# A change to a kernel

A Trainium2 kernel in raw Bass. Each change is traced through the code before it is run; then its result is given, and at the end why.

## The inputs

From the reference program:

~~~python
D_MODEL = 1024
BATCH = 1
SEQ = 256
DEPTH = 2
GRID_W = 64
CTX_LEN = 256
N_BRANCH = 3
BRANCH_W = 1024
Q_BLOCK = 128
EPS = 1e-6
ROPE_BASE = 10000.0
NEG_INF = -1e30
MLA_HEADS = 8
MLA_NOPE = 64
MLA_ROPE = 32
MLA_V = 128
MLA_Q_RANK = 384
MLA_KV_RANK = 256
DIFF_HEADS = 8
DIFF_HD = 64
DIFF_V = 2 * DIFF_HD
SWA_HEADS = 16
SWA_KV_HEADS = 4
SWA_GROUP = SWA_HEADS // SWA_KV_HEADS
SWA_HD = 64
WINDOW = 128
IN_SPLITS = (MLA_Q_RANK, MLA_KV_RANK, MLA_ROPE,
             DIFF_HEADS * 2 * DIFF_HD, DIFF_HEADS * 2 * DIFF_HD, DIFF_HEADS * DIFF_V,
             SWA_HEADS * SWA_HD, SWA_KV_HEADS * SWA_HD, SWA_KV_HEADS * SWA_HD,
             N_BRANCH * BRANCH_W, N_BRANCH * D_MODEL)
D_IN = sum(IN_SPLITS)
DEPTH_2 = 4
N_MIXERS = 3
CHUNK = 128
A_WIDTH = 2 * D_MODEL
A_GROUPS = 8
A_GROUP_DIM = A_WIDTH // A_GROUPS
HEAD_DIM = 128
B_HEADS = D_MODEL // HEAD_DIM
B_PATTERNS = ((128, 1), (512, 4), (2048, 16))
N_B_GROUPS = len(B_PATTERNS)
B_WIDTH = B_HEADS * HEAD_DIM
def setup_inputs(seed=0):
    out = dict(first_inputs(seed))
    for name, value in second_inputs(seed + 1).items():
        if name != "x":
            out[name + "_2"] = value
    return out
def setup_inputs(seed=0):
    import zlib
    import numpy as np
    out = dict(_drawn_inputs(seed))
    spreads = {}
    factors = {'b_mod': 3.304,
     'norm_g': 3.666,
     'mla_q_norm': 8.0,
     'mla_kv_norm': 8.0,
     'diff_subln': 6.383,
     'swa_sink': 8.0,
     'b_q_gain_2': 5.345,
     'b_k_gain_2': 6.35}
    for name, (base, spread) in spreads.items():
        noise = np.random.default_rng([zlib.crc32(name.encode()), seed]).standard_normal(out[name].shape)
        drawn = base * np.exp(spread * noise) if base else spread * noise
        out[name] = __import__('jax').numpy.asarray(drawn.astype(out[name].dtype))
    for name, factor in factors.items():
        out[name] = (out[name] * factor).astype(out[name].dtype)
    return out
~~~

## The kernel

This version passes the check below. Parts that the changes do not touch are left out, as marked.

~~~python
import math
from contextlib import ExitStack
import concourse.bass as bass
import numpy as np
from concourse import mybir
F32 = mybir.dt.float32
F32R = mybir.dt.float32r
ALU = mybir.AluOpType
ACT = mybir.ActivationFunctionType
AX_X = mybir.AxisListType.X
P = 128
D = 1024
# ... lines 13 to 18 left out
QR, KVR, ROT, NOPE, MV, MH = 384, 256, 32, 64, 128, 8
MQ = NOPE + ROT
# ... lines 21 to 26 left out
NBG = 3
# ... lines 28 to 56 left out
class Signals:
    def __init__(self, nc, ctx, known):
        self.nc, self.ctx, self.known = nc, ctx, known
        self.sems, self.count, self.seen = {}, {}, {}
# ... lines 61 to 64 left out
    def up(self, name, key=None):
        self.count[name] = self.count.get(name, 0) + 1
        self.seen[name, key] = (name, self.count[name])
        return self.sem(name), 1
    def same(self, name, key, other):
        self.seen[name, key] = (other, self.count[other])
    def emptying(self, name, key, job):
        self.seen[name, key] = ("emptied", job)
    def at(self, name, key=None):
        if not self.known:
            return self.sem(name), 1
        other, value = self.known[name, key]
        if other == "emptied":
            return self.emptied(value)
        return self.sem(other), value
    def nth(self, name, n):
        return self.sem(name), n
# ... lines 82 to 100 left out
        self.at = []
# ... lines 102 to 302 left out
C_PART = {"q": ("qc", slice(0, QR), 0), "kv": ("kvc", slice(QR, QR + KVR), 4)}
# ... lines 304 to 306 left out
SCALE = {0: MQ ** -0.5, 1: DHD ** -0.5, 2: SD ** -0.5, 3: P ** -0.5}
# ... lines 308 to 310 left out
def qk_parts(u):
    if u.kind == "mla_q":
        return MQ, 4
    return P, 4
def program(nc, dram, out, known):
    ctx = ExitStack()
    with ctx:
        S = Signals(nc, ctx, known)
# ... lines 319 to 327 left out
        X_AT = top[0]
# ... lines 329 to 341 left out
        R = top[0]
# ... lines 343 to 345 left out
        QH = place("q_high", [P, 8, 512], F32R, at=R)
        KH = place("k_high", [P, 8, 512], F32R, at=R + K16)
# ... lines 348 to 350 left out
        KL_X = place("k_low_by_x", [P, 8, 512], F32R, at=X_AT)
        Q_PARTS = place("q_parts", [P, 4, 4, 2, P], F32R, at=R + 4 * K16)
        KL_Q = place("k_low_by_q", [P, 16, 256], F32R, at=R)
# ... lines 354 to 405 left out
        COND = place("cond", [P, KD, 2])
# ... lines 407 to 430 left out
        POOL = {"wide": (0, 1, 2, 3), "turn": (4, 5), "out": (6, 7), "turn4": (4, 5, 6, 7), "out_turned": (6,), "back": (7,)}
        def mod_sums(l, j):
            if SUMMED.index((l, j)) % 2 == 0:
                return PTS[:, 0:1024].rearrange("p (s n) -> p s n", s=2)
            return SUMS_X if (l, j) in ((0, 5), (1, 3)) else SUMS_V
        def stage(n):
            return STG[:, 512 * (n % 4):512 * (n % 4) + 512]
        def probs_at(r, i):
            return stage(i) if r == 1 else STG[:, 512 * ((i + 4) % 6):512 * ((i + 4) % 6) + 512]
        def turned_at(r, n):
            slot = n % PT_SLOTS[r]
            return PTS_V if slot == 3 else PTS[:, 512 * slot:512 * slot + 512]
        def spare(n):
            return STG[:, 2048 + 512 * (n % 2):2560 + 512 * (n % 2)]
        def ps(key):
            return banks[S.bank(key)[0]]
        def q_low(l, r, h, n, t):
            if l:
# ... lines 449 to 455 stand in the diff
                return KL_Q[rows, 4 * (h - 4):4 * (h - 4) + 4:2, :]
            return KL_X[rows, h, 0:nk]
        def k_low(l, r, h, n, cols):
            if r == 2:
                return KL_K[:, h:h + n, cols]
            if l == 0:
                return KL_X[:, h:h + n, cols]
            return KL_Y[:, h:h + n, cols] if h < 4 else KL_ACC[:, h - 4:h - 4 + n, cols]
        staged = [(s[1], t) for s in steps if s[0] == "gemm" and s[1].kind in
                  ("mla_q", "rope", "swa_k", "b_qk") for t in s[1].tiles]
        stage_no = {(u.key, t): n for n, (u, t) in enumerate(staged)}
        busy = [step for step in steps if step[0] not in ("modulation", "small")]
        before_norm = {before[1].key for before, step in zip(busy, busy[1:]) if before[0] == "gemm" and
                       step[0] in ("norm", "mla_norm")}
        def turns_inside(u):
            return len(u.chunks) >= 4
        part_of = {c: n for n, c in enumerate(to_split)}
# ... lines 473 to 475 left out
        def landed_before(c):
            same = [b for b in range(max(0, c - first), c) if landed_in[b] == landed_in[c]]
            return same[-1] if same else None
# ... lines 479 to 494 left out
        def left_high_low(left, k, t):
# ... lines 496 to 506 left out
            s = slice(P * t, P * t + P)
# ... lines 508 to 521 left out
        def by_part(part, t, half):
            return part[:, 4 * half:4 * half + 4, 256 + P * (t - 2):256 + P * (t - 2) + P]
# ... lines 524 to 562 left out
        def parted(u, t):
            l, cols = u.key[1], slice(P * t, P * t + P)
            if u.kind == "swa_k":
                return KH[:, 0:4, cols], k_low(l, 2, 0, 4, cols), None
            j = u.more["j"]
            if u.more["name"] == "dk":
                return KH[:, 4 * j:4 * j + 4, cols], k_low(l, 1, 4 * j, 4, cols), None
# ... lines 570 to 580 left out
        def _(sp):
            def rows(name, src, at, count, which):
                sp.dma_start(ROWS[at:at + count, which, :], src).then_inc(S.sem("cond_landed"), 16)
# ... lines 584 to 606 left out
            for j in range(2):
                cols = slice(512 * j, 512 * j + 512)
# ... lines 609 to 613 left out
        def _(pool):
            def load(dst, src, name):
                pool.dma_start(dst, src).then_inc(S.sem(name), 16)
            def rows(name, src, at, count, which):
                load(ROWS[at:at + count, which, :], src, "rows_landed")
            def mix_maps(l, qt):
                def weight(n, t, h):
                    pool.wait_ge(*S.emptied(("s", l, 1, t, h, 0)))
                    nc.gpsimd.tensor_scalar(CC[:, n % 4, 1:2], LS[:, t % 2, 0, h:h + 1], NLAM[:, l:l + 1], None,
                                            ALU.mult).then_inc(*S.up("map_weight", (l, t, h)))
                todo = items(l, 1, qt)
                weight(0, *todo[0])
                for n, (t, h) in enumerate(todo):
                    nk = P * len(key_tiles(t))
                    p0, p1 = stage(n)[:, 0:nk], spare(n)[:, 0:nk]
                    if n + 1 < len(todo):
                        weight(n + 1, *todo[n + 1])
                    pool.wait_ge(*S.at("map_scaled", (l, t, h)))
                    nc.gpsimd.tensor_tensor(p0, p0, p1, ALU.add).then_inc(*S.up("maps_mixed", (l, t, h)))
                    S.same("probs", (l, 1, t, h), "maps_mixed")
# ... lines 634 to 639 stand in the diff
                for h in range(4, MH) if l else ():
                    spread(mla_k_low(l, h, rows, 512), KL_X[rows, 0, :].rearrange("p (a c) -> p a c", a=2))
                n = 4 if l else 8
                spread(KL_X[rows, 1:n, :], KL_X[rows, 0:1, :].to_broadcast([ROT, n - 1, 512]))
            def part_queries(l, qt):
                todo = items(l, 0, qt)
                pool.wait_ge(*S.at("c_normed", (l, "q")))
                for i in range(0, len(todo), 2):
                    t, h = todo[i]
# ... lines 649 to 656 stand in the diff
            def sliding(l, qt):
                for t in qt:
                    for g in range(2):
                        hs = slice(8 * g, 8 * g + 8)
                        first = 8 * (2 * (t - qt[0]) + g) % NM_RING
                        pool.wait_ge(*S.at("neg_max", ("s", l, 2, t, 8 * g + 7, 0)))
                        if (t, g) >= (qt[0] + 2, 0):
                            pool.wait_ge(*S.at("sink_added", (l, t - 2, g)))
                        nc.gpsimd.tensor_tensor(ES[:, t % 2, hs], SINK[:, l, hs], NM[:, first:first + 8, 0],
                                                ALU.add).then_inc(*S.up("sink_moved", (l, t, g)))
            def load_window(l, qt):
                for t in qt:
                    for j in range(2):
                        pool.wait_ge(*S.emptied((("t", l, 1, j), t)))
                load(WINDOW, dram["k_swa_mask"].rearrange("t p f -> p t f"), "window_landed")
            rows("b_mod", dram["b_mod"].rearrange("l (k p) -> (l k) p", p=P), VEC["b_mod"], 48, 0)
            rows("norm_g", dram["norm_g"].rearrange("l (k p) -> (l k) p", p=P), VEC["norm_g"], 16, 0)
            rows("q_norm", dram["mla_q_norm"].rearrange("l (k p) -> (l k) p", p=P), VEC["q_norm"], 6, 0)
# ... lines 675 to 742 left out
        def _(pe):
# ... lines 744 to 749 left out
            def take(pool, key):
                b = POOL[pool][turns[pool] % len(POOL[pool])]
                turns[pool] += 1
                if uses[b]:
                    pe.wait_ge(*S.nth(f"bank{b}_emptied", uses[b]))
# ... lines 755 to 759 left out
            def once(event):
                sem, value = event
                if (str(sem), value) not in waited:
                    waited.add((str(sem), value))
                    pe.wait_ge(sem, value)
# ... lines 765 to 767 left out
            def gemm_by_tile(u):
                step = 0
                for t in u.tiles:
                    b = take("wide", (u.key, t))
                    for n, (src, k0, kt, col, width) in enumerate(u.chunks):
# ... lines 773 to 779 left out
                        for kk in range(kt):
                            k = k0 + kk
                            once(left_ready(u.left, k, t))
                            high, low = left_high_low(u.left, k, t)
                            o = banks[b][:, 0:width]
                            wh, wl = WH[:, slot, kk, 0:width], WL[:, slot, kk, 0:width]
                            pe.matmul(o, high, wh, start=(k == 0), stop=False)
                            pe.matmul(o, high, wl, start=False, stop=False)
                            mm = pe.matmul(o, low, wh, start=False, stop=(k == u.kt - 1))
                        if n == len(u.chunks) - 1:
                            mm.then_inc(*fills(b))
                            if t == u.tiles[-1]:
                                S.same("w_used", c, f"bank{b}_filled")
                        elif t == u.tiles[-1]:
                            mm.then_inc(*S.up("w_used", c))
            def gemm_by_side(u):
                open_banks = {}
                step = 0
                for side in (CTX_TILES, LAT_TILES):
                    for n, (src, k0, kt, col, width) in enumerate(u.chunks):
# ... lines 800 to 806 left out
                        for t in side:
# ... lines 808 to 810 left out
                            for kk in range(kt):
                                k = k0 + kk
                                once(left_ready(u.left, k, t))
                                high, low = left_high_low(u.left, k, t)
                                o = banks[b][:, 0:width]
                                wh, wl = WH[:, slot, kk, 0:width], WL[:, slot, kk, 0:width]
                                pe.matmul(o, high, wh, start=(k == 0), stop=False)
                                pe.matmul(o, high, wl, start=False, stop=False)
                                mm = pe.matmul(o, low, wh, start=False, stop=(k == u.kt - 1))
                            if n == len(u.chunks) - 1:
                                mm.then_inc(*fills(b))
                                if t == u.tiles[-1]:
                                    S.same("w_used", c, f"bank{b}_filled")
                            elif t == u.tiles[-1]:
                                mm.then_inc(*S.up("w_used", c))
            def gemm(u, turned):
                open_banks = {}
                if u.more.get("by_tile"):
                    gemm_by_tile(u)
                    return
                if u.more.get("by_side"):
                    gemm_by_side(u)
                    return
                if u.kind == "mod":
                    j = u.key[2]
                    for n in range(len(u.chunks)):
# ... lines 837 to 840 left out
                        for k in {(2, 2): (0,), (2, 3): (1,), (1, 3): (2,), (3, 0): (3,)}.get((j, n), ()):
# ... lines 842 to 850 left out
                for n, (src, k0, kt, col, width) in enumerate(u.chunks):
                    while late and late[0][0] <= n:
                        turn(*late.pop(0)[1])
                    if u.more.get("head") and n == 1:
# ... lines 855 to 858 left out
                    if u.more.get("tail") and n in (1, 2):
# ... lines 860 to 865 left out
                    if u.more.get("tail") and n == 3 and u.more["r"] == 2:
# ... lines 867 to 870 left out
                    for t in u.tiles:
# ... lines 872 to 874 left out
                        for kk in range(kt):
                            k = k0 + kk
                            once(left_ready(u.left, k, t))
                            high, low = left_high_low(u.left, k, t)
                            o = banks[b][:, 0:width]
                            if u.more.get("across"):
                                high, low = left_all(u.left, k)
                                block = slice(P * t, P * t + P)
                                wh, wl = WH[:, slot, kk, block], WL[:, slot, kk, block]
                                pe.matmul(o, wh, high, start=(k == 0), stop=False)
                                pe.matmul(o, wh, low, start=False, stop=False)
                                mm = pe.matmul(o, wl, high, start=False, stop=(k == u.kt - 1))
                                continue
                            wh, wl = WH[:, slot, kk, 0:width], WL[:, slot, kk, 0:width]
                            pe.matmul(o, high, wh, start=(k == 0), stop=False)
                            pe.matmul(o, high, wl, start=False, stop=False)
                            mm = pe.matmul(o, low, wh, start=False, stop=(k == u.kt - 1))
                        if n == len(u.chunks) - 1:
                            mm.then_inc(*fills(b))
                            if t == u.tiles[-1]:
                                S.same("w_used", c, f"bank{b}_filled")
# ... lines 896 to 899 left out
            def keys_and_values(u):
# ... lines 901 to 905 left out
                keys, values = slice(0, 2 * NOPE), slice(2 * NOPE, u.width)
                for k in range(u.kt):
                    once(left_ready(u.left, k))
# ... lines 909 to 915 left out
                for side, tiles in (("ctx", CTX_TILES), ("lat", LAT_TILES)):
                    b = take("wide", (u.key, side))
                    for t in tiles:
                        o = banks[b][:, 256 * (t % 2):256 * (t % 2) + 256]
                        for k in range(u.kt):
                            high, low = left_high_low(u.left, k, t)
                            wh, wl = WH[:, slot, k, values], WL[:, slot, k, values]
                            pe.matmul(o, high, wh, start=(k == 0), stop=False)
                            pe.matmul(o, high, wl, start=False, stop=False)
                            mm = pe.matmul(o, low, wh, start=False, stop=(k == u.kt - 1))
                    mm.then_inc(*fills(b))
                S.same("w_used", c, f"bank{b}_filled")
            def ride(u, n, pool="out"):
# ... lines 929 to 932 left out
                once(left_ready(u.left, k0))
                once(S.at("banks_cleared"))
# ... lines 935 to 943 left out
                if last:
                    mm.then_inc(*fills(b))
                    S.same("w_used", c, f"bank{b}_filled")
                else:
                    mm.then_inc(*S.up("w_used", c))
            def turn(key, parts, pool="turn", after=()):
                for event in after:
                    once(S.at(*event))
# ... lines 952 to 982 left out
            def select(l, j, pool):
                once(S.emptied((("mod", l, j), 0)))
                once(S.at("selection"))
# ... lines 986 to 1015 left out
            def mla_norm(l, part, tiles):
                pass
            def turn_c(l, part, tiles):
                turn_late(3 if part == "kv" else 0,
                          [(("turn", "c", l, k), [(MC[:, t, P * k:P * k + P], P * t) for t in tiles], "turn4",
                            [("c_normed", (l, part))]) for k in C_PIECES[part]])
                if part == "kv":
                    rot = slice(QR + KVR - NOPE, QR + KVR + ROT)
                    turn_late(3, [(("turn", "rot", l), [(MC[:, t, rot], P * t) for t in tiles], "turn4",
                                   [("k_rot", l)])])
            def turn_qk(u):
                width, pieces = qk_parts(u)
                for t in u.tiles:
                    once(S.at("staged", (u.key, t)))
# ... lines 1030 to 1032 left out
            def qk_ready(l, r, t, h):
                if r == 0:
                    once(S.at("q_parted", (l, items(l, 0, LAT_TILES if l else ALL_TILES).index((t, h - h % 2)))))
                    once(S.at("k_parted", (l, h // 2)))
                    once((S.sem(f"rot_landed{l}"), 16 * (6 if l else 2)))
                    return
                q, k = {1: (("dq", l, h // 4), ("dk", l, h // 4)),
                        2: (("sq", l, h // 8), ("sk", l))}[r]
                once(S.emptied(("turn", q, t)))
                for kt in key_tiles(t):
                    once(S.emptied(("turn", k, kt)))
            def values_ready(l, r, t, h):
                for kt in key_tiles(t):
                    if r == 0:
                        once(S.emptied((("ukv", l, h // 2), "ctx" if kt in CTX_TILES else "lat")))
                        continue
                    once(S.emptied(({1: ("dv", l, h // 4), 2: ("sv", l)}[r], kt)))
            def attend_first(l, r, qt):
                pass
            def attend(l, r, qt, start=FIRST, stop=None):
                todo = items(l, r, qt)
                width = VALUE[r]
                for i in range(start, stop or len(todo)):
                    if i < len(todo):
                        t, h = todo[i]
# ... lines 1058 to 1066 stand in the diff
                        elif r == 1 or h % 2 == 0:
                            halves = [(h, 0), (h, 1)] if r == 1 else [(h, 0), (h + 1, 0)]
                            two = [take("turn4" if i < FIRST else "wide", ("s", l, r, t, hh, m)) for hh, m in halves]
                            hq, hk = (h, h) if r == 1 else (h // 2, h // 4)
                            q_high, k_high = QH[:, hq, P * t:P * t + P], KH[:, hk, 0:nk]
                            ql = q_low(l, r, hq, 1, t).rearrange("p a c -> p (a c)")
                            kl = k_low(l, r, hk, 1, slice(0, nk)).rearrange("p a c -> p (a c)")
                            for m, b in enumerate(two):
                                a = slice(64 * m, 64 * m + 64)
                                pe.matmul(banks[b][:, 0:nk], q_high[a], k_high[a], start=True, stop=False)
                            for m, b in enumerate(two):
                                a = slice(64 * m, 64 * m + 64)
                                pe.matmul(banks[b][:, 0:nk], ql[a], k_high[a], start=False, stop=False)
                            for m, b in enumerate(two):
                                a = slice(64 * m, 64 * m + 64)
                                pe.matmul(banks[b][:, 0:nk], q_high[a], kl[a], start=False,
                                          stop=True).then_inc(*fills(b))
                    if r == 2 and i % 2 == 0 and PV_LAG < i < len(todo):
# ... lines 1085 to 1094 left out
                    if r < 2 and i >= PV_LAG:
# ... lines 1096 to 1110 left out
                        if gn == GROUP[r] - 1:
                            mm.then_inc(*fills(open_bank))
                            S.same("pt_used", (l, r, n_item), f"bank{open_bank}_filled")
                        else:
                            mm.then_inc(*S.up("pt_used", (l, r, n_item)))
            def pair_values(l, todo, n):
# ... lines 1117 to 1124 left out
                cols = slice(64 * (h % 8), 64 * (h % 8) + P)
# ... lines 1126 to 1131 left out
                if h % 8 == 6:
                    mm.then_inc(*fills(b))
                    for m in range(2):
                        S.same("pt_used", (l, 2, n + m), f"bank{b}_filled")
                else:
                    mm.then_inc(*S.up("pt_used", (l, 2, n)))
                    S.same("pt_used", (l, 2, n + 1), "pt_used")
# ... lines 1139 to 1172 left out
            def a_mix(i, j):
                for t in LAT_TILES:
                    once(S.at("a_v_normed", (i, t)))
                for h in range(2):
                    once(S.emptied(("turn", "ws", i, h)))
# ... lines 1178 to 1196 left out
            def b_scores(i, t, h):
                nk = P * (t - 1)
                pool = "turn4" if i < FIRST else "wide"
                b = take(pool, ("bs", t, h, 0))
                for g in range(NBG):
# ... lines 1202 to 1204 left out
                    o = banks[b][:, nk * g:nk * g + nk] if not (g == 2 and t == 3) else banks[b][:, 0:nk]
                    mm = pe.matmul(o, QTB[:, g, h, P * (t - 2):P * (t - 2) + P], KTB[:, g, h, 0:nk],
                                   start=True, stop=True)
                mm.then_inc(*fills(b))
            def b_first():
                for u in units:
                    if u.kind == "b_qk":
                        for t in u.tiles:
                            once(S.emptied(("turn", u.key, t)))
                for i in range(FIRST):
                    b_scores(i, LAT_TILES[0], i)
            def b_attend():
                todo = [(t, h) for t in LAT_TILES for h in range(BH)]
                open_bank = None
                for i in range(FIRST, len(todo) + B_LAG + 1):
# ... lines 1220 to 1229 left out
                    if i > B_LAG:
# ... lines 1231 to 1234 left out
                        for g in range(NBG):
                            for kt in LAT_TILES[0:t - 1]:
                                once(S.emptied((("bv", g, h // 4), kt)))
# ... lines 1238 to 1246 left out
                        if h % 4 == 3:
                            mm.then_inc(*fills(open_bank))
                            S.same("b_pt_used", n_item, f"bank{open_bank}_filled")
# ... lines 1250 to 1260 left out
            def c_pool(q):
                pe.wait_ge(S.sem("pool_landed"), 32)
                for t in LAT_TILES:
                    once(S.emptied((("cx", q), t)))
# ... lines 1265 to 1288 left out
        def _(act):
# ... lines 1290 to 1299 left out
            def link(ins):
                ins.then_inc(*S.up("scalar_step"))
                act.wait_ge(*S.nth("scalar_step", S.count["scalar_step"]))
# ... lines 1303 to 1313 left out
            def take_spare():
                n = spares[0]
                spares[0] += 1
                if n >= 2:
                    act.wait_ge(*S.nth("spare_read", n - 1))
# ... lines 1319 to 1359 left out
            def take_out(u, t):
                w = u.width
                for key in ((u.key, t),):
                    src = ps(key)
                    if u.kind == "update":
                        l, j = u.more["l"], u.more["j"]
                        cols = slice(512 * j, 512 * j + 512)
# ... lines 1367 to 1396 left out
                    elif u.kind == "mla_kv":
                        j = u.more["j"]
                        if t == "keys":
                            for m in range(2):
                                last = nc.scalar.activation(KH[0:NOPE, 2 * j + m, :], src[NOPE * m:NOPE * m + NOPE, :],
# ... lines 1402 to 1474 left out
            def small():
                act.wait_ge(*S.at("lam_sums"))
                link(nc.scalar.activation(LAMS[:, :, :], LAMS[:, :, :], ACT.Exp))
                S.same("lam_exp", None, "scalar_step")
            def modulation(l, j):
                pass
            def norm(l, tiles):
# ... lines 1482 to 1499 left out
                if l == 0:
                    act.wait_ge(*S.at("x_inverse", l))
                    for half in range(2):
                        cols = slice(512 * half, 512 * half + 512)
# ... lines 1504 to 1529 left out
            def normalise(s):
# ... lines 1531 to 1535 left out
                for half in range(2):
                    cols = slice(512 * half, 512 * half + 512)
# ... lines 1538 to 1552 left out
            def split_h(which):
                for k in which:
# ... lines 1555 to 1558 left out
                    if k % 4 != 2:
                        act.wait_ge(*S.filled(key))
                        for s in range(2):
                            cols = slice(256 * s, 256 * s + 256)
# ... lines 1563 to 1573 left out
            def high(key, dst, src, scale=None):
# ... lines 1575 to 1593 left out
            def mla_norm(l, part, tiles):
                unit, cols, at = C_PART[part]
# ... lines 1596 to 1601 left out
                S.same("c_squares", (l, part), "scalar_step")
                act.wait_ge(*S.at("c_variance", (l, part)))
                nc.scalar.activation(STAT[:, 1, at + tiles[0]:at + 4], STAT[:, 1, at + tiles[0]:at + 4],
                                     ACT.Sqrt).then_inc(*S.up("c_deviation", (l, part)))
            def turn_c(l, part, tiles):
                if part == "kv":
                    prepare(by_key[("qc", l)].plast + 2)
                for k in C_PIECES[part]:
                    key = ("turn", "c", l, k)
                    col = VEC["q_norm"] + 3 * l + k if k < 3 else VEC["kv_norm"] + 2 * l + k - 3
                    high(key, CH[:, k, P * tiles[0]:512], ps(key)[:, P * tiles[0]:512], scale=VCOL[:, col:col + 1])
                if part == "kv":
                    high(("turn", "rot", l), KH[NOPE:MQ, 0, :], ps(("turn", "rot", l))[NOPE:MQ, :])
# ... lines 1615 to 1617 left out
            def turn_piece(u, n):
                width, pieces = qk_parts(u)
                for t in u.tiles[n:n + 1]:
# ... lines 1621 to 1625 left out
                    cols = slice(P * t, P * t + P)
                    if u.kind == "mla_q":
                        j = u.more["j"]
                        nc.scalar.mul(QT[0:MQ, 4 * j:4 * j + 4, cols], src, SCALE[0]).then_inc(*S.empties(key))
# ... lines 1630 to 1635 left out
            def attend(l, r, qt, start=FIRST, stop=None):
                todo = items(l, r, qt)
                ring = 4 if r == 1 else 6
                for i in range(start, stop or len(todo) + (LAG if r < 2 else PV_LAG + 1)):
# ... lines 1640 to 1645 left out
                    if i < len(todo):
                        t, h = todo[i]
                        nk = P * len(key_tiles(t))
                        if i >= ring:
                            act.wait_ge(*S.filled(("pt", l, r, *todo[i - ring])))
                        for m in range(MAPS[r]):
                            key = ("s", l, r, t, h, m)
                            dst = probs_at(r, i) if m == 0 else spare(i)
                            if m and i < 2:
                                act.wait_ge(*S.nth("spare_read", spares[0]))
# ... lines 1656 to 1658 left out
                            nc.scalar.activation(dst[:, 0:nk], ps(key)[:, 0:nk], ACT.Exp, bias=NM[:, i % NM_RING, m:m + 1],
# ... lines 1660 to 1663 left out
                    if r == 2 and i % 8 == 2 and i > 8:
                        tt, hh = todo[i - LAG]
                        hs = slice(hh - 7, hh + 1)
# ... lines 1667 to 1671 left out
            def turned(l, r, todo, n):
                t, h = todo[n]
                key = ("pt", l, r, t, h)
                nk = P * len(key_tiles(t))
# ... lines 1676 to 1678 left out
                nc.scalar.copy(turned_at(r, n)[:, 0:nk], ps(key)[:, 0:nk]).then_inc(*S.empties(key))
# ... lines 1680 to 1702 left out
            def turn_y(l, r, qt):
                a = P * qt[0]
                for k in range(KD):
# ... lines 1706 to 1709 left out
                    high(key, YH[:, k, a:512], ps(key)[:, a:512], scale=VCOL[:, col:col + 1] if r == 1 else None)
            def turn_acc(l, qt, half):
# ... lines 1712 to 1714 left out
                for k in range(4 * half, 4 * half + 4):
# ... lines 1716 to 1721 left out
                    high(key, AH[:, k, a:512], ps(key)[:, a:512])
# ... lines 1723 to 1726 left out
            def b_exponential(i, t, h):
                nk = NBG * P * (t - 1)
                pr = STG[:, 768 * (i % 4):768 * (i % 4) + nk]
# ... lines 1730 to 1754 left out
            def turn_wide(i, q):
                for h in range(2):
# ... lines 1757 to 1765 left out
                    else:
                        high(key, WIDEH[:, k:k + 2, :], ps(key)[:, :].rearrange("p (k c) -> p k c", k=2))
# ... lines 1768 to 1791 left out
            def by_high(t, half):
                key = ("turn", "by", t, half)
                high(key, by_part(HH, t, half), ps(key)[:, :].rearrange("p (k c) -> p k c", k=4))
# ... lines 1795 to 1797 left out
            def c_pool(q):
                for h in range(2):
                    key = ("turn", "pool", 2 * q + h)
                    k = 4 * q + 2 * h
                    high(key, WIDEH[:, k:k + 2, :], ps(key)[:, :].rearrange("p (k c) -> p k c", k=2))
# ... lines 1803 to 1818 left out
        def _(dve):
# ... lines 1820 to 1825 left out
            def link(ins):
                ins.then_inc(*S.up("vector_step"))
                dve.wait_ge(*S.nth("vector_step", S.count["vector_step"]))
# ... lines 1829 to 1842 left out
            def add_modulation(c, sums, m):
# ... lines 1844 to 1855 left out
                for kk in range(KT):
                    k = KT * m + kk
                    for s in sides:
                        part, scale = mod_sums(l, j)[:, s, :], COND[:, k, s:s + 1]
                        if k == 0:
                            ins = v.tensor_scalar(part, raw[:, kk, :], scale, None, ALU.mult)
                        else:
                            dve.wait_ge(*S.at("mod_step", (l, j, s, k - 1)))
                            ins = v.scalar_tensor_tensor(out=part, in0=raw[:, kk, :], scalar=scale, in1=part,
                                                         op0=ALU.mult, op1=ALU.add)
                        ins.then_inc(*S.up("mod_step", (l, j, s, k)))
                S.same("mod_added", c, "mod_step")
                if m == len(sums.chunks) - 1:
                    S.same("mod_summed", (l, j), "mod_step")
            def low(key, dst, src, hi, scale=None):
# ... lines 1871 to 1912 left out
            def take_out(u, t):
                for key in ((u.key, t),):
                    src = ps(key)
                    kind = u.kind
                    j = u.more.get("j")
                    cols = slice(512 * j, 512 * j + 512) if j is not None else None
                    if kind == "mla_kv":
                        if t == "keys":
                            l = u.more["l"]
                            dve.wait_ge(*S.at("turned_high", key))
                            for m in range(2):
                                h = 2 * j + m
                                lo = mla_k_low(l, h, slice(0, NOPE), 512)
                                hi, k_all = KH[0:NOPE, h, :], src[NOPE * m:NOPE * m + NOPE, :]
# ... lines 1927 to 1935 left out
                    elif kind == "mla_q" and t in LAT_TILES:
                        st = stage(stage_no[key])[:, 0:4 * MQ].rearrange("p (h f) -> p h f", h=4)[:, :, NOPE:MQ]
# ... lines 1938 to 1960 left out
                    elif kind in ("z", "a_z"):
# ... lines 1962 to 1977 left out
                        if kind == "z" and u.more["r"] == 1:
                            for q in range(4):
                                f, h = slice(P * q, P * q + P), 8 * t + 4 * j + q
# ... lines 1981 to 1985 left out
                        S.same(name, k2, "spare_read")
                    elif kind == "branch":
# ... lines 1988 to 1994 left out
                        else:
# ... lines 1996 to 2000 left out
                            S.same("acc_summed", (l, r, t, j), "vector_step")
                    elif kind == "update":
# ... lines 2003 to 2012 left out
                        S.same("x_updated", (l, t, j), "vector_step")
# ... lines 2014 to 2091 left out
            def small():
# ... lines 2093 to 2100 left out
                S.same("small_ready", None, "vector_step")
            def modulation(l, j):
# ... lines 2103 to 2106 left out
                sides = slice(summed_sides(l, j)[0], 2)
# ... lines 2108 to 2136 left out
            def deviation(l, tiles):
# ... lines 2138 to 2145 left out
                S.same("x_inverse", l, "vector_step")
            def norm(l, tiles):
                deviation(l, tiles)
                if l == 0:
                    for half in range(2):
                        cols = slice(512 * half, 512 * half + 512)
# ... lines 2152 to 2165 left out
            def renew(u):
# ... lines 2167 to 2169 left out
                def normalise(s):
                    t = 2 * s + 1
                    deviation((1, s), (2 * s, 2 * s + 1))
                    for half in range(2):
                        cols = slice(512 * half, 512 * half + 512)
# ... lines 2175 to 2258 left out
            def mla_norm(l, part, tiles):
                _, cols, at = C_PART[part]
                a, b = at + tiles[0], at + 4
                dve.wait_ge(*S.at("c_squares", (l, part)))
                v.tensor_scalar(STAT[:, 1, a:b], STAT[:, 0, a:b], 1.0 / (cols.stop - cols.start), EPS, ALU.mult,
                                ALU.add).then_inc(*S.up("c_variance", (l, part)))
                dve.wait_ge(*S.at("c_deviation", (l, part)))
# ... lines 2266 to 2268 left out
                ins.then_inc(*S.up("c_normed", (l, part)))
                if part == "q":
# ... lines 2271 to 2276 left out
                S.same("k_rot", l, "staged")
            def turn_c(l, part, tiles):
                if part == "kv":
                    prepare(by_key[("qc", l)].plast + 2)
                for k in C_PIECES[part]:
# ... lines 2282 to 2284 left out
                    low(key, CL[:, k, a:512], ps(key)[:, a:512], CH[:, k, a:512], scale=VCOL[:, col:col + 1])
                if part == "kv":
                    key = ("turn", "rot", l)
                    low(key, KL_X[NOPE:MQ, 0, :], ps(key)[NOPE:MQ, :], KH[NOPE:MQ, 0, :])
# ... lines 2289 to 2292 left out
            def turn_piece(u, n):
                if u.kind == "mla_q" and n < len(u.tiles) and by_vector(u, n):
# ... lines 2295 to 2298 left out
                    v.tensor_scalar(QT[0:MQ, 4 * j:4 * j + 4, P * t:P * t + P],
                                    ps(key)[0:MQ, :].rearrange("p (n c) -> p n c", n=4), SCALE[0], None,
                                    ALU.mult).then_inc(*S.empties(key))
                if u.kind in ("rope", "swa_k"):
                    for t in u.tiles[n:n + 1]:
# ... lines 2304 to 2307 left out
                        low(key, lo, ps(key)[:, :].rearrange("p (n c) -> p n c", n=4), hi, scale=scale)
# ... lines 2309 to 2320 left out
            def attend(l, r, qt, start=FIRST, stop=None):
                todo = items(l, r, qt)
                last_in_group = lambda n: todo[n][1] % GROUP[r] == GROUP[r] - 1
                for i in range(start, stop or len(todo) + PV_LAG + (2 if r < 2 else 5)):
                    if i == (len(todo) // 2 + 2 if l else len(todo)):
                        prepare(by_key[("z", l, r, 0 if r else 1)].pfirst + PART_SLOTS)
                    if i < len(todo):
                        t, h = todo[i]
                        nk = P * len(key_tiles(t))
                        for m in range(MAPS[r]):
# ... lines 2331 to 2333 left out
                            if r == 2:
                                if i == 0:
                                    dve.wait_ge(S.sem("window_landed"), 16 * (l + 1))
                                mx = v.tensor_tensor_reduce(out=s[:, 0:nk], in0=s[:, 0:nk],
                                                            in1=WINDOW[:, 1 if t == 3 else 0, 0:nk], scale=-1.0,
                                                            scalar=NSINK[:, l, h:h + 1], op0=ALU.add, op1=ALU.min,
                                                            accum_out=NM[:, i % NM_RING, 0:1])
                            else:
                                mx = v.tensor_reduce(NM[:, i % NM_RING, m:m + 1], s[:, 0:nk], AX_X, ALU.max, negate=True)
# ... lines 2343 to 2345 left out
                    if r != 1 and LAG <= i < len(todo) + LAG and (i - LAG) % 2 == 0:
# ... lines 2347 to 2349 left out
                        nk = P * len(key_tiles(t))
# ... lines 2351 to 2353 left out
                        v.tensor_copy(turned_at(r, n)[:, 0:nk], ps(key)[:, 0:nk]).then_inc(*S.empties(key))
# ... lines 2355 to 2359 left out
            def combine(l, n, t, h):
                nk = P * len(key_tiles(t))
# ... lines 2362 to 2366 left out
                p1 = spare(n)[:, 0:nk]
                v.tensor_scalar(p1, p1, c[:, 0:1], c[:, 1:2], ALU.mult, ALU.mult).then_inc(*S.up("map_scaled", (l, t, h)))
            def outputs(l, r, t, g):
                n = GROUP[r]
                hs = slice(n * g, n * g + n)
# ... lines 2372 to 2376 left out
                if r == 2:
                    dve.wait_ge(*S.at("sink_exp", (l, t, g)))
                    link(v.tensor_tensor(RL[:, t % 2, 1, hs], sums, ES[:, t % 2, hs], ALU.add))
                    S.same("sink_added", (l, t, g), "vector_step")
# ... lines 2381 to 2385 left out
                if (r, g) == (0, 0):
                    for h in range(n):
                        f = slice(w * h, w * h + w)
# ... lines 2389 to 2411 left out
            def turn_y(l, r, qt):
                a = P * qt[0]
                for k in range(KD):
# ... lines 2415 to 2418 left out
                    low(key, YL[:, k, a:512], ps(key)[:, a:512], YH[:, k, a:512],
                        scale=VCOL[:, col:col + 1] if r == 1 else None)
            def turn_acc(l, qt, half):
# ... lines 2422 to 2424 left out
                for k in range(4 * half, 4 * half + 4):
# ... lines 2426 to 2431 left out
                    low(key, AL[:, k, a:512], ps(key)[:, a:512], AH[:, k, a:512])
            def gates(l, kinds):
                pass
            def final_norm():
# ... lines 2436 to 2440 left out
                for half in range(2):
                    cols = slice(512 * half, 512 * half + 512)
# ... lines 2443 to 2476 left out
            def turn_wide(i, q):
                for h in range(2):
# ... lines 2479 to 2488 left out
                    else:
                        low(key, WIDEL[:, k:k + 2, :], ps(key)[:, :].rearrange("p (k c) -> p k c", k=2),
                            WIDEH[:, k:k + 2, :])
            def b_maximum(i, t, h):
                nk = P * (t - 1)
                pr = STG[:, 768 * (i % 4):768 * (i % 4) + NBG * nk]
                split = NBG if t == 2 else 2
                mask = BMASK[:, :, P:256] if t == 2 else BMASK[:, :, :]
                for part, (a, b) in enumerate(((0, split), (split, NBG))):
                    if a == b:
                        continue
                    key = ("bs", t, h, part)
                    dve.wait_ge(*S.filled(key))
                    ins = v.tensor_tensor_reduce(out=pr[:, nk * a:nk * b].rearrange("p (g k) -> p g k", g=b - a),
                                                 in0=ps(key)[:, 0:nk * (b - a)].rearrange("p (g k) -> p g k", g=b - a),
                                                 in1=mask[:, a:b, :], scale=-1.0,
                                                 scalar=NM[:, i % 8, 1:2] if part else -NEG, op0=ALU.add, op1=ALU.min,
# ... lines 2506 to 2512 left out
            def b_attend():
                todo = [(t, h) for t in LAT_TILES for h in range(BH)]
                for i in range(FIRST, len(todo) + B_LAG + 3):
# ... lines 2516 to 2523 left out
                    if i >= B_LAG + 3 and todo[i - B_LAG - 3][1] % 4 == 3:
                        t, g = todo[i - B_LAG - 3][0], todo[i - B_LAG - 3][1] // 4
                        hs = slice(4 * g, 4 * g + 4)
# ... lines 2527 to 2539 left out
            def by_low(t, half):
                key = ("turn", "by", t, half)
                low(key, by_part(HL, t, half), ps(key)[:, :].rearrange("p (k c) -> p k c", k=4),
# ... lines 2543 to 2546 left out
            def c_pool(q):
                for h in range(2):
                    key = ("turn", "pool", 2 * q + h)
                    k = 4 * q + 2 * h
                    low(key, WIDEL[:, k:k + 2, :], ps(key)[:, :].rearrange("p (k c) -> p k c", k=2),
# ... lines 2552 to 2618 left out
~~~

## The check

Each version is built for the chip and then run in the instruction-level simulator with its race detector on. The run must end, and the outputs must be finite and agree with the reference within bounds. A version can fail by a data race, a semaphore race, a deadlock, NaN or inf, wrong values, a read of memory that it has not written, or a refusal by the build. The simulator fills memory that was never written with NaN and refuses most reads of bytes that still belong to an earlier tile.

## Change 1, to the kernel above

~~~diff
--- before.py
+++ after.py
@@ -449,7 +449,7 @@
                 return QL_LAT[:, h:h + n, P * (t - 2):P * (t - 2) + P]
             return (QL_ACC if r == 1 else QL_X)[:, h:h + n, P * t:P * t + P]
         def q_pair(i):
-            pair = Q_PARTS[0:MQ, i // 2 % 4, 2:4, :, :]
+            pair = Q_PARTS[:, i // 2 % 4, 2:4, :, :]
             return pair[:, 0, :, :], pair[:, 1, :, :]
         def mla_k_low(l, h, rows, nk):
             if l and h > 3:
@@ -634,6 +634,13 @@
             def spread_rotated(l):
                 rows = slice(NOPE, MQ)
                 pool.wait_ge(*S.at("rot_split", l))
+                rest = slice(MQ, P)
+                for part in [KL_X[rest, 0:4, :]] + (
+                        [KL_Q[rest, 4 * h:4 * h + 4:2, :] for h in range(4)] if l
+                        else [KL_X[rest, 4:8, :], KH[rest, 0:4, :], KH[rest, 4:8, :]]):
+                    pool.wait_ge(*S.nth("padded", S.count["padded"])) if S.count.get("padded") else None
+                    nc.gpsimd.memset(part.bitcast(F32), 0.0).then_inc(*S.up("padded"))
+                pool.wait_ge(*S.nth("padded", S.count["padded"]))
                 def spread(dst, src):
                     pool.dma_start(dst, src).then_inc(S.sem(f"rot_landed{l}"), 16)
                 spread(KH[rows, 1:8, :], KH[rows, 0:1, :].to_broadcast([ROT, 7, 512]))
@@ -649,8 +656,13 @@
                     q = QT[0:MQ, h:h + 2, P * t:P * t + P]
                     high, low = q_pair(i)
                     pool.wait_ge(*S.emptied(("turn", ("uq", l, h // 4), t)))
+                    if i == 0:
+                        nc.gpsimd.memset(Q_PARTS[MQ:P, :, 2:4, :, :].bitcast(F32), 0.0).then_inc(*S.up("padded"))
+                        S.same("rows_padded", l, "padded")
+                        pool.wait_ge(*S.nth("padded", S.count["padded"]))
                     if i >= 8:
                         pool.wait_ge(*S.filled(("s", l, 0, *todo[i - 7], 0)))
+                    high, low = high[0:MQ], low[0:MQ]
                     nc.gpsimd.tensor_copy(high, q).then_inc(*S.up("q_high", (l, i)))
                     pool.wait_ge(*S.at("q_high", (l, i)))
                     nc.gpsimd.tensor_tensor(low, q, high.bitcast(F32), ALU.subtract).then_inc(*S.up("q_parted", (l, i)))
@@ -1058,9 +1070,10 @@
                         nk = P * len(key_tiles(t))
                         qk_ready(l, r, t, h)
                         if r == 0:
+                            once(S.at("rows_padded", l))
                             b = take("turn4" if i < FIRST else "wide", ("s", l, r, t, h, 0))
                             high, low = (part[:, i % 2, :] for part in q_pair(i))
-                            k_high, kl = KH[0:MQ, h, 0:nk], mla_k_low(l, h, slice(0, MQ), nk)
+                            k_high, kl = KH[:, h, 0:nk], mla_k_low(l, h, slice(0, P), nk)
                             pe.matmul(banks[b][:, 0:nk], high, k_high, start=True, stop=False)
                             pe.matmul(banks[b][:, 0:nk], low, k_high, start=False, stop=False)
                             pe.matmul(banks[b][:, 0:nk], high, kl, start=False, stop=True).then_inc(*fills(b))
~~~

### Trace

1. The hunks, in order.
 - `q_pair`: the view of Q_PARTS grows from partitions 0:96 to 0:128.
 - `spread_rotated`: Pool memsets partitions 96:128 of KL_X and, by layer, KH or KL_Q, with a new semaphore `padded`.
 - `part_queries`: at `i == 0`, Pool memsets Q_PARTS[96:128, :, 2:4]. It aliases `rows_padded` to `padded` and cuts `high, low` back to 96 rows.
 - PE `attend`, `r == 0`: a wait on `rows_padded`; k_high and kl become 128 rows, so K goes from 96 to 128.

2. Shapes.
 - `q_pair(i)` gives two views [128, 2, 128]. PE takes `part[:, i % 2, :]`, so the stationary operand is [128,128]. `KH[:, h, 0:nk]` is [128, nk].
 - In layer 0, `KL_X[rows, h, 0:nk]` is [128, nk]. In layer 1 with h = 5, `KL_Q[rows, 4:8:2, :]` is [128, 2, 256], 512 elements. Only the partition count moved.
 - Output rows are the 128 queries, and nk is at most 512, one bank. All operands start at partition 0.
 - Pool's copy still has `high[0:MQ]` [96,2,128] against `q` [96,2,128]. The shapes close.

3. Memset operands.
 - `rest = slice(96, 128)` is 32 partitions starting on a quadrant. All targets are SBUF, so the rule that GpSimd cannot touch PSUM is not involved.
 - `KL_Q[rest, 4*h:4*h+4:2, :]` for h = 0..3 covers slots 0,2; 4,6; 8,10; 12,14. These are the slots `mla_k_low` reads for heads 4..7.
 - Each memset writes through `.bitcast(F32)` into a tensor that PE reads as F32R. Zero is exact in either form. The Trainium skill does not say that a producer must be typed F32R, and the printed lines give no build message either way. This is a residual doubt, not a fault shown.

4. Semaphore `padded`, layer 0, taking `spread_rotated` first.
 - The list has KL_X 0:4, KL_X 4:8, KH 0:4 and KH 4:8. The first memset raises to 1; before each later one Pool waits for 1, 2, 3, and after the loop for 4. At most one increment is in flight.
 - `part_queries` raises to 5 and waits for 5; `rows_padded` for layer 0 is 5.
 - If Pool's main body calls the functions in the other order (that body is left out), the values are 1 and then 2..5. Layer 1 adds 1 + 4 + 1.
 - Only Pool increments, each increment waited for before the next, so no wait is met by a different one. The conditional expression skips the wait only while the count is empty.

5. Does PE see the key padding before reading it?
 - Pool waits for the last memset before its first `spread` DMA, and that DMA's completion raises `rot_landed{l}`.
 - PE's `qk_ready` waits for `16 * (6 if l else 2)`. Layer 0 has two spreads (KH, KL_X); layer 1 has KH, four KL_Q and one KL_X, six in all.
 - A full count therefore comes after every memset. Closed by `once((S.sem(f"rot_landed{l}"), ...))`.

6. Does PE see the query padding? `once(S.at("rows_padded", l))` is on the memset's own increment, ahead of the matmuls. The memset covers all four pair slots, so i = 0, i = 6 (slot 3), i = 8 (slot 0 again) and i = 30 (slot 3) all read zeros. The per-item copies write only rows 0:96 and leave the zeros in place.

7. Could the key memsets land on live data of an alias?
 - KL_X lies at X_AT, and KL_Q lies at R with QH. The previous code already writes partitions 64:96 of the same columns after the same `rot_split` wait: KL_X slots 1:8 or 1:4, KL_Q's even slots and KH slots 1:8, by DMA. KL_X slot 0 and KH slot 0 were written before `rot_split` by DVE and ACT.
 - A full-height aliased tensor touches partitions 96:128 in the same instructions as 64:96, so the wait that orders the DMA orders the memset. A tensor living only in the top 32 partitions would escape this; the `place` lines that could show one are left out.
 - KL_Q's odd slots are left alone. In layer 1 the query data is written at latent columns, so if QT shares R (its placement is left out), even slots correspond to its unused context halves.

8. KH in layer 1 is not padded: the conditional list takes KL_Q instead. Does that bring wrong scores?
 - The stationary `high` and `low` have zero rows 96:128, so each product with a finite KH row is exactly zero.
 - Under KH's own name, layer 0 wrote the full height: `KH[:, 4 * j:4 * j + 4, cols]` for dk, and `KH[:, 0:4, cols]` for swa_k. Those pieces cover all eight slots.
 - These are finite staged keys. Whether a third tensor overlays R + K16 between the layers cannot be seen in the placements left out.
 - For ordering, PE waited for `S.emptied(("turn", k, kt))` in layer 0, before layer 1's reads. Values stay unchanged.

9. The memset at i == 0 reaches pair slots 1..3 earlier than the old code, which first wrote slot 1 at i = 2 and slot 2 at i = 4. Can an alias still be in use there?
 - Pool has waited for `c_normed` and for `emptied(("turn", ("uq", l, 0), t))`. At i = 2 the old wait was the same event, so slot 1 has identical protection.
 - Slots 2 and 3 formerly also waited for `("uq", l, 1)`, at i = 4. An alias of Q_PARTS[:, 2:4, 2:4] live until the second uq tile would race. No printed line reads such an alias in that interval, and `c_normed` looks like the guard for this region.
 - Within the tensor, layer 1's memset follows a uq turn that PE made after its layer 0 attention. TensorE matmuls start and complete in program order, by the Trainium skill's TensorE page, so the old readers are done.

10. Later writers of the widened rows: the next full-height writes to KH (dk) must already follow PE's MLA reads of rows 0:96 by the same matmuls. The wider operand adds no instruction to those waits. The slot recycle `S.filled(("s", l, 0, *todo[i - 7], 0))` is unchanged, and at i = 8 it names item 1, the second reader of slot 0.

11. Could Pool stall in a cycle? The new Pool waits are only on Pool's own memsets. PE's wait on `rows_padded` needs the memset at i = 0, which comes after `emptied` of the first uq turn, already required for `q_parted` of item 0. No new dependency leads back to PE attention. Does neighbour order between Q7 cores matter? The rows 96:128 that Pool memsets are not read by Pool, and rows 0:96 are not touched by the memset.

12. Weighing: shapes, zero coverage, the new semaphore and the ordering of each new read close on printed lines. The riskiest new access is PE's read of partitions 96:128 of KH in layer 1, closed by the full-height layer 0 writes and by the zero query rows from the `Q_PARTS[MQ:P, ...]` memset. Remaining doubt is over unseen placements (an alias of pair slots 2 and 3 or of KH) and the typing of the F32 memset. The forecast is a pass.

Verdict before the run: it passes the check (chance of passing: 73 in 100).

### Result

The version read memory that it had not written, or went out of bounds.

~~~text
RuntimeError: Attempt to read data for sbuf tensor k_high_61 (id: 18) accessed memory that's potentially conflicting with
  - x_normed_1_83 (line 327, 
~~~

## Trying a fix

The message names a refused read of `k_high_61`, the tensor `KH`, on bytes that conflict with `x_normed_1_83`. The number 327 is the line printed for `x_normed_1`; the rest of the message is cut off. The widened operand `KH[:, h, 0:nk]` reads partitions 96:128, which MLA keys never fill: they write rows 0:64 and 64:96. The change memsets those partitions of `KH` only in the `else` arm, for layer 0. Step 8 relied on layer 0's finite rows surviving, but `x_normed_1` overlays them and was likely written again by the norm before layer 1's MLA. Zero query rows do not make such a read legal. The repair has to write all eight slots of `KH` in rows 96:128 in layer 1 too. `spread_rotated` is the place, since `rot_landed1` already orders its memsets before PE.

~~~diff
--- before.py
+++ after.py
@@ -636,7 +636,7 @@
                 pool.wait_ge(*S.at("rot_split", l))
                 rest = slice(MQ, P)
-                for part in [KL_X[rest, 0:4, :]] + (
+                for part in [KL_X[rest, 0:4, :], KH[rest, 0:4, :], KH[rest, 4:8, :]] + (
                         [KL_Q[rest, 4 * h:4 * h + 4:2, :] for h in range(4)] if l
-                        else [KL_X[rest, 4:8, :], KH[rest, 0:4, :], KH[rest, 4:8, :]]):
+                        else [KL_X[rest, 4:8, :]]):
                     pool.wait_ge(*S.nth("padded", S.count["padded"])) if S.count.get("padded") else None
                     nc.gpsimd.memset(part.bitcast(F32), 0.0).then_inc(*S.up("padded"))
~~~

Both layers now zero rows 96:128 of all eight `KH` slots before the spreads, so PE reads bytes that `KH` owns. Layer 0 keeps its four memsets and layer 1 has seven; `padded` is counted by `up`, so no literal changes, and `rot_landed` still counts two and six DMAs. The new writes follow `rot_split`, as the DMAs into rows 64:96 do. The remaining risk is an unseen alias with other lifetimes in the top rows, or a similar fault in `KL_Q` or `Q_PARTS`. Chance of passing: 80 in 100.

The patched version passed the check.

The run confirms that zeroing `KH` rows 96:128 in layer 1 as well closes the refused read; the patched version was not run on a chip. The patch removes the refused read by writing those bytes, and keeps the whole widening to 128 rows. It gives up two more Pool memsets in layer 1, which that layer's `spread` DMAs must follow. The run does not show when `x_normed_1` was written. That the norm wrote it again before layer 1's MLA stays an inference, because its placement and its writes are in lines left out.

## Why change 1 failed

The rule that decides the case is the check's own: it refuses most reads of bytes that still belong to an earlier tile, and this matmul's read of `KH` whatever value multiplies them. The MLA matmuls before the change read only `KH[0:MQ, h, 0:nk]`, and layer 1 writes those rows anew under KH's own name before them.

On a chip, the leftovers would be multiplied by query rows zeroed by `Q_PARTS[MQ:P, ...]`. Finite leftovers add exactly zero, and `x_normed_1` holds normalised activations, so likely only the checker objects (not run).

The trace in hindsight. Step 8 went wrong. It saw that layer 1 skips KH, then closed on "layer 0 wrote the full height" and "finite staged keys", assuming that those bytes stayed KH's between the layers. It noted that an overlay there could not be seen, then weighed only arithmetic and ordering. The printed code gave the warning: `at=R + K16` places KH by hand in a region where printed tensors overlay one another (`KL_Q` and QH both lie at R), the earlier read stopped at `0:MQ`, and the new list refreshed KH only when `l` is 0. No printed layer 1 write to rows 96:128 under KH's name comes before the MLA matmuls. That was the ground for forecasting a refused read, though the placement of `x_normed_1` is not printed.

Step 12 repeated the error by closing its riskiest access on the layer 0 writes. Step 7's case that full-height aliases share the protection of rows 64:96 rests on placements not printed; the run of the patched version, which adds such memsets to KH in layer 1, reports nothing against it.

To carry over. When a matmul operand is widened to padded rows, check for every layer that each widened buffer's new rows are written under its own name, after the last write of any other tensor to the bytes read and before the read, even where the other operand is zero.
